# A change to a kernel

A Trainium2 kernel in raw Bass. Each change is traced through the code before it is run; then its result is given, and at the end why.

## The inputs

From the reference program:

~~~python
D_MODEL = 1024
BATCH = 1
SEQ = 1024
DEPTH = 1
DEC_BATCH = 8
DEC_SEQ = 4
PAST_LEN = 1024
PAGE_SIZE = 128
PLE_DIM = 256
GROUP_W = D_MODEL // 4
CONV_W = 3
POOL_WINDOWS = (2, 4, 8, 16)
POOL_GW = GROUP_W // len(POOL_WINDOWS)
POOL_BUF = max(POOL_WINDOWS) - 1
DSA_HEADS = 4
DSA_HD = GROUP_W // DSA_HEADS
IDX_HEADS = 8
IDX_HD = 64
IDX_SCALE = IDX_HEADS ** -0.5 * IDX_HD ** -0.5
TOPK_MAX = 256
DIFF_HEADS = 4
DIFF_VD = GROUP_W // DIFF_HEADS
DIFF_QD = DIFF_VD // 2
D_FF = 2816
Q_BLOCK = 128
EPS = 1e-6
SPLIT_SIZES = (GROUP_W, GROUP_W, GROUP_W,
               GROUP_W,
               DSA_HEADS * DSA_HD, DSA_HD, DSA_HD,
               IDX_HEADS * IDX_HD, IDX_HEADS, IDX_HD,
               DIFF_HEADS * 2 * DIFF_QD, DIFF_HEADS * 2 * DIFF_QD, DIFF_HEADS * DIFF_VD)
D_IN = sum(SPLIT_SIZES)
kernel_name = 'hymba_style_hybrid_decode_step'
~~~

The reference program's inputs, by name, type and shape:

~~~text
x_prompt: float32 [1, 1024, 1024]
x_sample: float32 [8, 4, 1024]
state_conv_a: float32 [1, 8, 2, 256]
state_pool: float32 [1, 8, 15, 256]
state_ffn: float32 [1, 8, 2, 2816]
cache_c_k: float32 [80, 1, 128, 64]
cache_c_v: float32 [80, 1, 128, 64]
cache_c_idx: float32 [80, 1, 128, 64]
cache_d_k: float32 [80, 1, 128, 4, 64]
cache_d_v: float32 [80, 1, 128, 4, 64]
page_table: int32 [8, 8]
p_prompt: float32 [1, 1, 1024, 256]
p_sample: float32 [1, 8, 4, 256]
norm_mix: float32 [1, 1024]
w_in: float32 [1, 1024, 2760]
conv_a: float32 [1, 3, 256]
pool_maps: float32 [1, 4, 64, 64]
pool_scale: float32 [1, 256]
diff_lambda: float32 [1, 4, 32]
diff_subln: float32 [1, 64]
w_out: float32 [1, 1024, 1024]
norm_ffn: float32 [1, 1024]
w_gate: float32 [1, 1024, 2816]
w_up: float32 [1, 1024, 2816]
conv_ffn: float32 [1, 3, 2816]
w_down: float32 [1, 2816, 1024]
norm_ple: float32 [1, 1024]
w_ple_gate: float32 [1, 1024, 1024]
w_ple: float32 [1, 256, 1024]
norm_final: float32 [1024]
~~~

## The kernel

This version passes the check below. Parts that the changes do not touch are left out, as marked.

~~~python
import math
from contextlib import ExitStack
import numpy as np
import concourse.bass as bass
from concourse import mybir
P = 128
D = 1024
KC = D // P
SEQ, DB, DT = 1024, 8, 4
NS = DB * DT
NT = SEQ + NS
QT = SEQ // P
PAST, PAGE = 1024, 128
NPG = PAST // PAGE
NK = PAST + NS
# ... lines 16 to 19 left out
HD = 64
# ... lines 21 to 30 left out
NBP = SEQ - NA
CB = NB // 2
# ... lines 33 to 40 left out
GB, PV, CQ, DQ = 0, 2, 4, 6
KC2, DK, GC, GH, CV, DV, KI2, QI = 0, 1, 3, 5, 5, 3, 7, 8
NZS = 12
TILES = list(range(TA, QT))
SC_AT = {i: sum((j + 1) * P for j in TILES if j < i) for i in TILES}
# ... lines 46 to 56 left out
FSPLIT = 12
# ... lines 58 to 63 left out
    at, out = 0, {}
# ... lines 65 to 75 left out
def ff_block(kind, f, half=0):
# ... lines 77 to 90 left out
    for kind in ("g", "u"):
# ... lines 92 to 122 left out
FIRST_Q = {q[4]: n for n, q in reversed(list(enumerate(QUANTA)))}
PROMPT = ("diff", "dsa")
ITEMS = [("none", 0, 0)] * 2
for kind in PROMPT:
# ... lines 127 to 149 left out
NU_A = 4
# ... lines 151 to 154 left out
        place = 4 * (u // 2) + u % 2
    else:
        v = u - NU_A
        place = 4 * (IDX_STEP + v // 6) + (0, 0, 1, 1, 2, 3)[v % 6]
# ... lines 159 to 165 left out
    for place, w in places:
# ... lines 167 to 204 left out
    kind, f, c = QUANTA[n][:3]
    last = limit(n + 2)
    if kind in ("pb", "out", "d"):
# ... lines 208 to 210 left out
        last = min(last, limit(down))
        at = put(FREE_AT, min(DONE[gate] + 1, limit(gate + 2)), gate)
        at = put(CONV_AT, min(at + 1, last), f)
        at = put(TANH_AT, min(at + 1, last), f)
        tanh_at = at
        at = put(MUL_AT, min(max(at, DONE[n] + 1), last), f)
# ... lines 217 to 220 left out
for s in range(NZ + 2, NFIRST):
    if s in SKIPPED:
        continue
    first = limit(FIRST_Q[s])
    at = put(HI_AT, min(DONE[LAST_Q[s - 3]] + 2, first), s)
# ... lines 226 to 272 left out
page_places(IDX_PAGES_AT, [(b, g) for g in range(NPG) for b in range(DB)], 4 * PROJ_END, 4 * SIDX_STEP - 4)
for j in range(DB // 2):
    own = [(j, b, g) for b in range(2) for g in range(NPG)]
    page_places(KEYS_AT, own, 4 * SDIFF[j - 1] + 1 if j else 4 * B_FIRST - 2, 4 * SDIFF[j] - 2)
    page_places(VALUES_AT, own, 4 * SDIFF[j - 1] + 10 if j else 4 * B_FIRST - 2, 4 * SDIFF[j] + 6)
for j in range(DB // 2):
    page_places(DSA_PAGES_AT, [(j, b, g) for b in range(2) for g in range(NPG)],
# ... lines 280 to 286 stand in the diff
for n in range(NN):
    if n >= 2 and ITEMS[n - 2][0] in ("sdiff", "sdsa"):
        USES.append(("so", n - 2))
    if ends_tile(n - 4):
# ... lines 291 to 300 stand in the diff
    u16, bf16 = mybir.dt.uint16, mybir.dt.bfloat16
    ALU, ACT, AX = mybir.AluOpType, mybir.ActivationFunctionType, mybir.AxisListType
    with ExitStack() as ctx:
        def sb(name, shape, dt=f32):
            return ctx.enter_context(nc.sbuf_tensor(name, shape, dt))
        def sem(name):
            return ctx.enter_context(nc.semaphore(name))
        AT_H = 0
        AT_XA = AT_H + KC * NT
        AT_XB = AT_XA + 2 * KC * NA
        AT_Z = AT_XB + 2 * KC * NB
        AT_W = AT_Z + NZS * NT
        AT_TN = AT_W + 6 * KC * P
        AT_TOK = AT_TN + 2720
# ... lines 315 to 317 left out
        def at(name, shape, word, dt=f32):
# ... lines 319 to 323 left out
        H = at("H", [P, KC, NT], AT_H)
# ... lines 325 to 328 left out
        Z = at("Z", [P, NZS, NT], AT_Z)
# ... lines 330 to 333 left out
        dtok, ctok = at("dtok", [P, QT + 1, 256], AT_TOK), at("ctok", [P, QT + 1, 72], AT_TOK + (QT + 1) * 256)
# ... lines 335 to 339 left out
        SC = at("SC", [P, SC_N], AT_XB)
# ... lines 341 to 344 left out
        JUNK = AT_XB + SC_N + 2 * SEQ + 6 * NA
        junk_b = at("junk_b", [P, NK], JUNK, u16)
        act_junk, ones_b = at("act_junk", [P, NK], JUNK + NK // 2, bf16), at("ones_b", [P, NK], JUNK + NK // 2, u16)
        od, osqs, omean, orstd = (at(name, [P, 64], JUNK + NK + 64 * a) for a, name in enumerate(("od", "osqs", "omean", "orstd")))
# ... lines 349 to 352 left out
        so_rows = at("so_rows", [P, 256], AT_XA + KC * NA + NPG * 256)
        qcz, qdz = at("qcz", [P, DB // 2, 32], AT_Z + KI2 * NT + 4096), at("qdz", [P, 2, DB, 32], AT_Z + KI2 * NT + 4224)
        so = at("so", [P, DB, 64], AT_Z + KI2 * NT + 4736)
        ge_a, gv_a = at("ge_a", [P, 2, NA + 2], AT_TN), at("gv_a", [P, 2, NA + 2], AT_TN + 2 * NA + 8)
        T1_b = at("T1_b", [P, NK], AT_TN + 4 * NA + 16, u16)
        ot, yt = at("ot", [P, 256], AT_TN + 2208), at("yt", [P, 256], AT_TN + 2464)
# ... lines 359 to 383 left out
        wcol, wcp = tiny[:, 0:2], tiny[:, 42:58]
# ... lines 385 to 392 left out
        eps = sb("eps", [P, 1])
        neghalf = sb("neghalf", [P, QT])
        subln = sb("subln", [P, 1])
        ps8 = ctx.enter_context(nc.psum_tensor("ps", [P, 8, 512], f32))
        spill = nc.dram_tensor("score_spill", (P, SC_N), f32, kind="Internal").ap()
        def c_(name, rows=P):
            at, n = CONST[name]
            return cst[0:rows, at:at + n]
        def early_(name, rows=P):
            at, n = EARLY[name]
            return early[0:rows, at:at + n]
        def p_(name):
            at, n = PARAM[name]
# ... lines 406 to 411 stand in the diff
        part_a, part_b = slice(0, NA), slice(NA, NT)
        class Chain:
# ... lines 414 to 441 left out
        def split_hi(act, slot, load_no):
            act.wait_ge(w_raw[slot], 16 * load_no)
            nc.scalar.activation(wh[:, slot], wr[:, slot], ACT.Copy).then_inc(w_hi, 1)
        def hi_of(act, s):
            split_hi(act, s % 3, s // 3 + 1)
        def split_lo(dve, s, slot):
            dve.wait_ge(w_hi, split_no(s) + 1)
            nc.vector.tensor_tensor(wl[:, slot], wr[:, slot], wh[:, slot].bitcast(f32), ALU.subtract).then_inc(w_lo, 1)
        def lo_of(dve, s):
            split_lo(dve, s, s % 3)
        def load_block(sp, block, slot):
            src = d["weights"][block] if type(block) is int else d["weights"][bass.ds(block, 1)].rearrange("o p k m -> p (o k) m")
            sp.dma_start(wr[:, slot], src).then_inc(w_raw[slot], 16)
        def three(t, w_at, x_at, k):
            return ((wh, wl, wh)[t])[:, w_at, k], (x_at[0], x_at[0], x_at[1])[t]
        class Norm:
# ... lines 458 to 470 left out
            def square(self, act, k):
                if k >= 3:
                    self.until(act, self.sum, k - 2)
                nc.scalar.activation(self.rows[0 if k == 0 else 1 + k % 2], self.src(k), ACT.Square).then_inc(self.sq, 1)
            def add(self, dve, k):
# ... lines 476 to 478 left out
                nc.vector.tensor_tensor(self.rows[0], self.rows[0], self.rows[1 + k % 2], ALU.add).then_inc(self.sum, 1)
# ... lines 480 to 484 left out
            def act_stat(self, act):
                self.until(act, self.stat, 1)
                last = nc.scalar.activation(stats[:, 0:self.full], self.sums[:, 0:self.full], ACT.Identity, bias=eps[:, :], scale=1.0 / D)
                if self.rest:
                    last = nc.scalar.activation(stats[0:NS, QT:QT + 1], self.sums[0:NS, self.full:self.full + 1], ACT.Identity,
                                                bias=eps[0:NS, :], scale=1.0 / D)
# ... lines 491 to 504 left out
                    last = nc.vector.tensor_scalar(diag_s[:, :], c_("ident", NS)[:, 0:NS], stats[0:NS, 10 + QT:11 + QT], None, ALU.mult)
# ... lines 506 to 519 left out
            def act_hi(self, act, k):
                self.until(act, self.xn, k + 1)
                nc.scalar.activation(self.split[0][:, k], self.rows[1 + k % 2], ACT.Copy).then_inc(self.hi, 1)
# ... lines 523 to 553 left out
        tr_mm, use_cp, pv_mm = sem("transposed"), sem("transposes_copied"), sem("values_product")
        ss_ready, head_rstd, yt_ready, o_read = sem("head_squares"), sem("head_rstd"), sem("tile_output"), sem("tile_read")
# ... lines 556 to 567 left out
        def real(n):
            return sum(item[0] != "none" for item in ITEMS[:max(n, 0)])
        def maps_of(n):
            return {"none": 0, "dsa": 1}.get(ITEMS[n][0], 2)
        def unit(n, m=0):
            return sum(maps_of(a) for a in range(n)) + m
        def tile_no(n):
            return sum(item[0] in PROMPT for item in ITEMS[:n]) // 4
        def diff_tiles(n):
            return sum(item[0] == "diff" for item in ITEMS[:n]) // 4
        def in_a(n):
            return n < A_END
        def logits(n, m=0):
            return (Pb_a if in_a(n) else Pb_b)[:, 2 if m else n % 2]
        def probs_t(n):
            return (PT_a if in_a(n) else PT_b)[:, n % 2]
# ... lines 584 to 591 left out
        def gate_up_a(f):
            slot = f % 8 if f < FSPLIT else low_slot(f)
# ... lines 594 to 596 left out
        def gate_up_split(f, high):
            slot = low_slot(f) + 2 * high
# ... lines 599 to 603 left out
        def pe_quantum(pe, n, j):
# ... lines 605 to 626 left out
            if kind == "d" and f >= QUADS:
                cols = slice(0, NA)
                chunk_no = FSPLIT + 2 * (f - QUADS) + k
                w, x = three(t, s % 3, (gate_up_split(chunk_no, True), gate_up_split(chunk_no, False)), 4 * k + c % 4)
            elif kind in ("g", "u") and f >= FSPLIT:
                cols = slice(0, NA)
                w, x = three(t, s % 3, (xl_a[:, k], xh_a[:, k]), k)
            elif kind == "d":
                cols = slice(0, NA)
                rows = 8 // count
                w, x = wr[:, s % 3, rows * j + c % rows], gate_up_a(4 * f + j)
            elif kind in ("g", "u"):
                cols = slice(0, NA)
                w, x = wr[:, s % 3, j], x_a[:, j]
            elif kind == "pb":
                cols = slice(0, CB)
                w, x = three(t, s % 3, (xh_b[:, k, c * CB:(c + 1) * CB], xl_b[:, k, c * CB:(c + 1) * CB]), k)
            else:
                cols = slice(0, NA)
# ... lines 646 to 666 left out
        def act_evacuate(act, n):
# ... lines 668 to 670 left out
            cols, w = (part_a, NA) if kind == "pa" else (slice(NA + c * CB, NA + (c + 1) * CB), CB)
            src = bank(6 + n % 2)[:, 0:w]
# ... lines 673 to 796 left out
        def dve_conv(dve, link, c, second):
            cols, w = (part_b, NBP) if second else (part_a, NA)
            first = cols.start
# ... lines 800 to 824 left out
            nc.vector.tensor_tensor(H[:, GB + c, first:first + w], H[:, GB + c, first:first + w], T[:, 0:w], ALU.mult).then_inc(conv_done, 1)
# ... lines 826 to 828 left out
        def dve_pool(dve, link, c, second):
            cols, w = (part_b, NBP) if second else (part_a, NA)
            first = cols.start
# ... lines 832 to 874 left out
                link(finish(0, A, 8))
                last = finish(1, E, 16)
# ... lines 877 to 885 stand in the diff
            if kind == "v":
                t = use[1]
# ... lines 888 to 908 stand in the diff
            act.wait_ge(tr_mm, TR_OF[use] + 1)
# ... lines 910 to 925 stand in the diff
            src = relu_a if u < NU_A else relu_b
            dst = SC_a[:, a:a + w] if u < NU_A else SC[:, SC_AT[i] + a:SC_AT[i] + a + w]
            return src[:, u % 2, :, 0:w], dst
# ... lines 929 to 941 left out
        def act_idx_unit(act, u):
# ... lines 943 to 949 left out
            nc.scalar.activation(idx_cols(u)[0], ps8[:, b:b + 2, 0:w], ACT.Relu, scale=IDX_SCALE).then_inc(idx_relu, 1)
        def dve_idx_unit(dve, link, u):
            i, a, w, p = UNITS[u]
            r, dst = idx_cols(u)
            diag = a + w == (i + 1) * P
            dve.wait_ge(idx_relu, u + 1)
            if u == 0:
                dve.wait_ge(use_cp, USE_OF["v", 2] + 1)
# ... lines 958 to 983 left out
        def dve_wsel(dve, link):
            dve.wait_ge(use_cp, USE_OF[("wcol",)] + 1)
            for g in range(2):
                link(nc.vector.tensor_tensor_reduce(out=small[:, 20:28], in0=wcp[:, 8 * g:8 * g + 8], in1=early_("hsel"), scale=1.0,
                                                    scalar=0.0, op0=ALU.mult, op1=ALU.add, accum_out=wcol[:, g:g + 1]))
                nc.vector.tensor_scalar(wsel[:, g], early_(f"sel{g}"), wcol[:, g:g + 1], None, ALU.mult).then_inc(wsel_set, 1)
        def pe_sidx(pe):
            for odd in range(2):
                pe.wait_ge(k_in[odd], 16 * NPG * DB // 2)
# ... lines 993 to 1016 left out
        def dve_sscore(dve):
# ... lines 1018 to 1020 left out
            nc.vector.tensor_tensor(SC[0:NS, SC_S + PAST:SC_N], bank(5)[0:NS, 128:128 + NS], c_("newmask", NS), ALU.add).then_inc(sscored, 1)
# ... lines 1022 to 1195 left out
            nc.vector.tensor_scalar(subln[:, :], p_("subln"), 1.0 - LAM_INIT, None, ALU.mult)
# ... lines 1197 to 1209 left out
        def pe_logits(pe, n):
# ... lines 1211 to 1234 left out
            elif kind == "sdiff":
                pe.wait_ge(copied, 2)
                pe.wait_ge(dk_in, 16 * 2 * NPG * (i + 1))
# ... lines 1238 to 1247 left out
            else:
                pe.wait_ge(c_in[i % 2], 16 * 4 * NPG * (i // 2 + 1))
                for m in range(2):
                    for half in range(1 if m else 2):
                        w = NS if m else 512
                        at = PAST * m + 512 * half
                        dst = flat(u + m)[0:32, half * 512:half * 512 + w]
                        keys = Z[:, KC2, SEQ:NT] if m else dsa_keys(i)[:, 512 * half:512 * half + 512]
                        nc.tensor.matmul(dst, qcz[:, i], keys, start=True, stop=False)
                        last = nc.tensor.matmul(dst, c_("rep", NS)[:, 32 * i:32 * i + 32], SC[0:NS, SC_S + at:SC_S + at + w],
                                                start=False, stop=True)
                    last.then_inc(qk_mm, 1)
        def pe_outputs(pe, n):
# ... lines 1261 to 1291 stand in the diff
            kind, i, h = ITEMS[n]
            if c >= chunks(n):
                return
# ... lines 1295 to 1324 stand in the diff
            for u in UNITS_AT.get(place, ()):
                pe_idx_unit(pe, u)
# ... lines 1327 to 1332 left out
            if place == NORM_AT + 2:
                pe.wait_ge(o_read, 2 * TA)
# ... lines 1335 to 1341 left out
            if p == 2:
                for use in MISC_AT.get(n, ()):
                    pe_misc(pe, use)
                if n:
                    pe_transposes(pe, n - 1, 0)
            if p == 3 and n:
# ... lines 1348 to 1353 stand in the diff
                return
            act.wait_ge(neg_max, real(n) + 1)
            prompt = kind in PROMPT
            rows, S = (P, (i + 1) * P) if prompt else (sample_rows(kind), NK)
            for m in range(maps_of(n) if prompt else 1):
                col = 2 * (n % 2) + m
                p = logits(n, m)[0:rows, 0:S]
                last = nc.scalar.activation(p, p, ACT.Exp, bias=nm[0:rows, col:col + 1], scale=SCALE[kind], accum_out=sm[0:rows, col:col + 1])
            last.then_inc(exp_done, 1)
        def act_sample(act, n):
            kind, i, h = ITEMS[n]
            if kind not in ("sdiff", "sdsa"):
# ... lines 1366 to 1374 stand in the diff
            last.then_inc(use_cp, 1)
        def act_sample_back(act, n):
# ... lines 1377 to 1383 stand in the diff
            kind, i, h = ITEMS[n]
# ... lines 1385 to 1391 stand in the diff
            if c >= chunks(n):
                return
# ... lines 1394 to 1411 stand in the diff
            for h in range(4):
                half = slice(HD * (h % 2), HD * (h % 2) + HD)
                for par in range(2):
                    last = nc.scalar.activation(qcz[HD * par:HD * par + HD, :, par * 16 + h * 4:par * 16 + h * 4 + 4],
                                                samples(H[half, CQ + h // 2])[:, par:DB:2], ACT.Copy)
# ... lines 1417 to 1423 left out
        def act_mix_a(act):
            act.wait_ge(use_cp, USE_OF["y", A_END - 1] + 1)
            act.wait_ge(use_cp, 1 + max(USE_OF["maps", c, 2] for c in range(2)))
            act.wait_ge(wsel_set, 2)
            act.wait_ge(conv_done, 4)
            for k in range(KC):
                nc.scalar.activation(xh_a[:, k], H[:, k, part_a], ACT.Copy).then_inc(y_hi_a, 1)
        def dve_mix_a(dve):
            for k in range(KC):
                dve.wait_ge(y_hi_a, k + 1)
                nc.vector.tensor_tensor(xl_a[:, k], H[:, k, part_a], xh_a[:, k].bitcast(f32), ALU.subtract).then_inc(y_lo_a, 1)
# ... lines 1435 to 1437 left out
        def act_mixers(act, place):
            n, p = divmod(place, 4)
            for u in UNITS_AT.get(place, ()):
                act_idx_unit(act, u)
# ... lines 1442 to 1447 stand in the diff
                if n >= 2:
                    act_sample(act, n - 2)
# ... lines 1450 to 1452 left out
            if p == 2:
                for use in MISC_AT.get(n, ()):
# ... lines 1455 to 1461 stand in the diff
                if n == MIX_STEP:
                    act_mix_a(act)
                if n == B_FIRST:
                    act_sample_copies(act)
            if p == 3 and n:
                act_transposed(act, n - 1, 1)
                if n >= 2 and ITEMS[n - 2][0] == "sdiff":
# ... lines 1469 to 1476 left out
        def dve_maxima(dve, link, n):
# ... lines 1478 to 1481 left out
            if chunks(n - 2):
                dve.wait_ge(tr_mm, TR_OF["tr", n - 2, chunks(n - 2) - 1] + 1)
            if real(n):
                dve.wait_ge(combined, real(n))
            for m in range(maps_of(n)):
                u = unit(n, m)
                dve.wait_ge(qk_mm, u + 1)
                src, top = flat(u), mx[:, c + m:c + m + 1]
# ... lines 1490 to 1511 left out
        def dve_finish(dve, link, n):
            kind, i, h = ITEMS[n]
            if kind == "none":
                return
            S, c, a = (i + 1) * P, 2 * (n % 2), 4 * (tile_no(n) % 2) + h
            dve.wait_ge(exp_done, real(n) + 1)
            if kind == "diff":
                nc.vector.reciprocal(rs4[:, a:a + 1], sm[:, c:c + 1])
                link(nc.vector.reciprocal(cf[:, c + 1:c + 2], sm[:, c + 1:c + 2]))
                link(nc.vector.scalar_tensor_tensor(cf[:, c + 1:c + 2], cf[:, c + 1:c + 2], sm[:, c:c + 1], small[:, 32:33], ALU.mult, ALU.mult))
                nc.vector.scalar_tensor_tensor(logits(n)[:, 0:S], logits(n, 1)[:, 0:S], cf[:, c + 1:c + 2], logits(n)[:, 0:S],
                                               ALU.mult, ALU.add).then_inc(combined, 1)
            elif kind == "dsa":
                nc.vector.reciprocal(rs4[:, a:a + 1], sm[:, c:c + 1]).then_inc(combined, 1)
            else:
                rows = sample_rows(kind)
                k = cf[0:rows, c:c + 1]
                link(nc.vector.reciprocal(k, sm[0:rows, c:c + 1]))
                if kind == "sdiff":
                    link(nc.vector.tensor_tensor(k, k, small[0:rows, 33:34], ALU.mult))
                nc.vector.tensor_scalar(logits(n)[0:rows, 0:NK], logits(n)[0:rows, 0:NK], k, None, ALU.mult).then_inc(combined, 1)
        def dve_tile(dve, link, n):
            if not ends_tile(n):
                return
            kind, i, h = ITEMS[n]
            tile = tile_no(n)
            dve.wait_ge(pv_mm, real(n) + 1)
            dve.wait_ge(combined, real(n) + 1)
            if tile:
# ... lines 1541 to 1547 stand in the diff
                nc.vector.tensor_tensor(heads(ot[:, :]), o, inverse, ALU.mult).then_inc(o_read, 1)
                dve.wait_ge(o_read, tile + 1)
                link(nc.vector.tensor_tensor(yt[:, :], ot[:, :], ot[:, :], ALU.mult))
                link(nc.vector.tensor_reduce(rs4[:, 8:12], heads(yt[:, :]), AX.X, ALU.add))
                nc.vector.tensor_scalar(rs4[:, 12:16], rs4[:, 8:12], 1.0 / HD, EPS, ALU.mult, ALU.add).then_inc(ss_ready, 1)
                dve.wait_ge(head_rstd, diff_tiles(n) + 1)
                nc.vector.tensor_tensor(heads(yt[:, :]), heads(ot[:, :]), rs4[:, 16:20].unsqueeze(2).to_broadcast([P, 4, HD]),
                                        ALU.mult).then_inc(yt_ready, 1)
            else:
                nc.vector.tensor_tensor(heads(ot[:, :]), o, inverse, ALU.mult).then_inc(o_read, 1)
                dve.wait_ge(o_read, tile + 1)
                nc.vector.tensor_copy(yt[:, :], ot[:, :]).then_inc(yt_ready, 1)
        def dve_sdiff_sum(dve, chain):
            last = max(n for n, item in enumerate(ITEMS) if item[0] == "sdiff")
            dve.wait_ge(use_cp, USE_OF["sot", last] + 1)
# ... lines 1563 to 1569 left out
            nc.vector.tensor_tensor(osqs[:, :], od[:, :], od[:, :], ALU.mult).then_inc(dsq, 1)
        def pool_sdiff(pool):
            pool.wait_ge(use_cp, USE_OF[("dsum",)] + 1)
            nc.gpsimd.tensor_tensor(orstd[:, :], omean[:, :], neghalf[:, 0:1].to_broadcast([P, 64]), ALU.pow).then_inc(drstd, 1)
# ... lines 1574 to 1579 left out
        def dve_mixers(dve, chain, place):
            link = chain.link
            n, p = divmod(place, 4)
            for u in UNITS_AT.get(place, ()):
                dve_idx_unit(dve, link, u)
            if n == SIDX_STEP and p == 3:
                dve_sscore(dve)
            if p == 0:
                if n >= 3:
                    dve_tile(dve, link, n - 3)
                dve_maxima(dve, link, n)
                if n == 1:
                    dve_lambda(dve, link)
                if n in CONVB_STEP:
                    dve_conv(dve, link, CONVB_STEP[n], True)
                if n in POOLB_STEP:
                    dve_pool(dve, link, POOLB_STEP[n], True)
            if p == 1:
                dve_stage(dve, link, n, 1)
                if n == WCOL_STEP + 1:
                    dve_wsel(dve, link)
            if p == 2:
                dve_stage(dve, link, n, 2)
                if n == MIX_STEP:
                    dve_mix_a(dve)
                if n == B_FIRST:
                    dve.wait_ge(sidx_mm, 1)
                    nc.vector.memset(qcz[:, :, :], 0.0)
                    nc.vector.memset(qdz[:, :, :, :], 0.0).then_inc(zeroed, 1)
                if n == SDIFF_TAIL:
                    dve_sdiff_sum(dve, chain)
# ... lines 1611 to 1618 stand in the diff
            if place == NORM_AT + 1:
                norm_ffn_a.dve_diag(dve)
# ... lines 1621 to 1627 left out
        STORES = [("c_k", Z[0:HD, KC2], "ka", 0), ("c_idx", Z[0:HD, KI2], "ka", 0), ("c_v", Z[0:HD, CV], "cv", 0)]
        STORES += [("d_v", Z[:, DV + j], "dv", j) for j in range(2)] + [("d_k", Z[:, DK + j], "dk", j) for j in range(2)]
        LAST_UNIT_AT = {max(p for p, us in UNITS_AT.items() if TILE_UNITS[i] - 1 in us): j for j, i in enumerate(TILES)}
        SEARCHED_AT = [4 * n + p for (n, p), s in B_STAGE_AT.items() if s == "found"][0]
        def pool_spill(pool, j):
            at, S, rows = arrays_b[j]
            pool.dma_start(spill[0:rows, at:at + S], SC[0:rows, at:at + S]).then_inc((sc_saved if j < NTOP - 1 else ssc_saved)[0], 16)
        def pool_mixers(pool, place):
            n, p = divmod(place, 4)
            if p == 0 and ends_tile(n - 3) and ITEMS[n - 3][0] == "diff":
                pool.wait_ge(ss_ready, diff_tiles(n - 3) + 1)
                nc.gpsimd.tensor_tensor(rs4[:, 16:20], rs4[:, 12:16], neghalf[:, 0:4], ALU.pow).then_inc(head_rstd, 1)
            for name, src, block_name, j in STORES:
                if place == pos_after(block_name, j) + 1:
                    pool.wait_ge(evac, NZ + 2 * PROJ.index((block_name, j)) + 2)
                    pool.dma_start(d[name][j] if name[0] == "d" else d[name], src).then_inc(outs_stored, 16)
            if place == 4 * MIX_STEP + 2:
                for k in range(KC):
                    pool.wait_ge(y_lo_a, k + 1)
                    pool.dma_start(H[:, k, part_a], d["xT"][k, :, part_a]).then_inc(x_again_a, 16)
# ... lines 1648 to 1746 left out
        def product_b(pe, first_bank, slot, ready=None):
            order = [(k, c) for k in range(KC) for c in range(2)] if ready else [(k, c) for c in range(2) for k in range(KC)]
            for k, c in order:
                if ready and c == 0:
                    ready(k)
                cols = slice(c * CB, (c + 1) * CB)
# ... lines 1753 to 1756 left out
        def act_mix_b(act):
            act.wait_ge(dy, 2)
            act.wait_ge(use_cp, len(USES))
            for k in range(KC):
                if k == 2:
                    hi_of(act, OB)
                nc.scalar.activation(xh_b[:, k], H[:, k, part_b], ACT.Copy).then_inc(y_hi_b, 1)
# ... lines 1764 to 1882 left out
        def pe_gate_up(pe, g, s):
            for q in range(2):
                f, n, slot = 2 * g + q, gate_block(g, q, s), gate_slot(q, s)
                first = s == 0 and q == 0
# ... lines 1887 to 1901 left out
        def pe_down(pe, g, s):
# ... lines 1903 to 1905 left out
            for m in range(KC):
                if m % 4 == 0:
                    pe.wait_ge(w_lo, split_no(down_block(g, s)) + m // 4 + 1)
                slot = (down_slot(s) + m // 4) % 3
                for c in range(2):
# ... lines 1911 to 1913 left out
                    for q in range(2):
                        cols = slice(c * CB, (c + 1) * CB)
# ... lines 1916 to 1920 left out
        def act_gate_up(act, g, s):
            for q in range(2):
                f, slot = 2 * g + q, gate_slot(q, s)
# ... lines 1924 to 1943 left out
        def act_down(act, g, s):
            slot = down_slot(s)
# ... lines 1946 to 1949 left out
        def dve_gate_up(dve, chain, g, s):
            link = chain.link
            for q in range(2):
                f, n, slot = 2 * g + q, gate_block(g, q, s), gate_slot(q, s)
# ... lines 1954 to 1983 left out
        def dve_down(dve, g, s):
            for m in range(KC):
# ... lines 1986 to 1989 left out
                for c in range(2):
# ... lines 1991 to 1994 left out
                    cols = H[:, m, NA + c * CB:NA + (c + 1) * CB]
# ... lines 1996 to 2077 left out
        def pe_ple_b(pe):
            pe.wait_ge(p_lo, 4)
            norm_ple_b.until(pe, norm_ple_b.std, 1)
            for m in range(KC):
# ... lines 2082 to 2084 left out
                for c in range(2):
# ... lines 2086 to 2088 left out
                    for q in range(2):
                        cols = slice(c * CB, (c + 1) * CB)
# ... lines 2091 to 2171 left out
        def dve_gate_a(dve, link, m):
# ... lines 2173 to 2175 left out
            nc.vector.tensor_tensor(H[:, m, part_a], H[:, m, part_a], SG_a[:, m % 2], ALU.add).then_inc(h_ple_a, 1)
        def dve_tail(dve, link):
# ... lines 2178 to 2196 left out
            for m in range(KC):
# ... lines 2198 to 2201 left out
                nc.vector.tensor_tensor(H[:, m, part_b], H[:, m, part_b], SG_b[:, m % 2], ALU.add).then_inc(h_ple, 1)
# ... lines 2203 to 2219 left out
        def _(sp):
            for k in range(KC):
                sp.dma_start(H[:, k, part_a], d["xT"][k, :, part_a]).then_inc(x_loaded[k // 2], 16)
            for n in range(3):
                load_block(sp, n, n)
            for k in range(KC):
                sp.dma_start(H[:, k, part_b], d["xT"][k, :, part_b]).then_inc(xb_loaded[k // 2], 16)
# ... lines 2227 to 2234 left out
        def _(pool):
# ... lines 2236 to 2248 left out
            for k in range(KC):
                pool.wait_ge(y_lo_b, k + 1)
                pool.dma_start(H[:, k, part_b], d["xT"][k, :, part_b]).then_inc(x_again_b[k // 4], 16)
# ... lines 2252 to 2262 left out
        def _(act):
# ... lines 2264 to 2274 left out
            act_first_projection(act)
            for place in range(NPOS):
# ... lines 2277 to 2282 stand in the diff
            act_tail(act)
        @block.vector
        def _(dve):
            nc.vector.memset(eps[:, :], EPS)
# ... lines 2287 to 2312 left out
        def _(pe):
            pe.wait_ge(ones_set, 1)
            norm_a.pe_sums(pe)
            norm_a.pe_bcast(pe)
            pe_first_projection(pe)
# ... lines 2318 to 2323 stand in the diff
def weight_blocks(w_in, w_out, w_gate, w_up, w_down, w_ple, w_ple_gate):
    def rows(w):
        return w.reshape(KC, P, P).transpose(1, 0, 2)
    out = []
    for name, j in PROJ:
        w = np.concatenate([w_in[:, a:a + n] for a, n in COLS_OF[name](j)], axis=1)
        out.append(rows(np.pad(w, ((0, 0), (0, P - w.shape[1])))))
# ... lines 2331 to 2351 left out
        at, n = CONST[name]
# ... lines 2353 to 2381 left out
def early_constants(i):
    c = np.zeros((P, EARLY_N), np.float32)
    def put(name, a):
        at, n = EARLY[name]
# ... lines 2386 to 2392 left out
    maps = np.zeros((P, 2, P), np.float32)
# ... lines 2394 to 2404 left out
        at, n = PARAM[name]
# ... lines 2406 to 2413 left out
    put("subln", np.tile(i["diff_subln"][0], 2)[:, None])
# ... lines 2415 to 2466 left out
~~~

## The check

Each version is built for the chip and then run in the instruction-level simulator with its race detector on. The run must end, and the outputs must be finite and agree with the reference within bounds. A version can fail by a data race, a semaphore race, a deadlock, NaN or inf, wrong values, a read of memory that it has not written, or a refusal by the build. The simulator fills memory that was never written with NaN and refuses most reads of bytes that still belong to an earlier tile.

## Change 1, to the kernel above

~~~diff
--- before.py
+++ after.py
@@ -280,7 +280,10 @@
                 4 * (SDSA[j - 2] if j >= 2 else SDIFF[-1]) + 10, 4 * SDSA[j] - 3)
 def chunks(n):
     kind, i, h = ITEMS[n]
-    return {"none": 0, "sdiff": 2, "sdsa": 1}.get(kind, (i + 4) // 4)
+    return {"none": 0, "sdiff": 2, "sdsa": 1}.get(kind, 1 if i < 4 else 2 if i < 6 else 3)
+def blocks(n, c):
+    i = ITEMS[n][1]
+    return range(*((0, min(4, i + 1)), (4, min(6, i + 1)), (6, i + 1))[c])
 def ends_tile(n):
     return 0 <= n < NN and ITEMS[n][0] in PROMPT and ITEMS[n][2] == 3
 USES = []
@@ -291,10 +294,15 @@
         USES.append(("y", n - 4))
     USES += MISC_AT.get(n, [])
     if n >= 1:
-        USES += [("tr", n - 1, c) for c in range(chunks(n - 1))]
+        USES += [("tr", n - 1, c) for c in range(min(2, chunks(n - 1)))]
     if n >= 2 and ITEMS[n - 2][0] == "sdiff":
         USES.append(("sot", n - 2))
+    if n >= 1 and chunks(n - 1) == 3:
+        USES.append(("tr", n - 1, 2))
 USE_OF = {use: k for k, use in enumerate(USES)}
+def narrow(use):
+    return use[0] in ("so", "y", "wcol", "dsum") or use[0] == "tr" and use[2] == 1
+BEFORE = {use: max((j for j in range(k) if narrow(USES[j]) == narrow(use)), default=-1) for k, use in enumerate(USES)}
 TR_OF = {use: sum(a[0] != "so" for a in USES[:k]) for k, use in enumerate(USES)}
 def build(nc, d):
     f32, f32r, i32 = mybir.dt.float32, mybir.dt.float32r, mybir.dt.int32
@@ -406,6 +414,8 @@
             return par[:, at:at + n]
         def bank(j):
             return ps8[:, j]
+        def use_at(use):
+            return ps8[:, 5, 256:512] if narrow(use) else ps8[:, 4]
         def flat(u, rows=slice(0, P)):
             return ps8[rows, 2 * (u % 2):2 * (u % 2) + 2].rearrange("p a b -> p (a b)")
         samples = lambda a: a[:, SEQ:NT].rearrange("p (b t) -> p b t", t=DT)
@@ -877,9 +887,8 @@
             last.then_inc(pool_done, 1)
             dve.wait_ge(pool_done, 2 * second + c + 1)
         def pe_use(pe, use):
-            k = USE_OF[use]
-            if k:
-                pe.wait_ge(use_cp, k)
+            if BEFORE[use] >= 0:
+                pe.wait_ge(use_cp, BEFORE[use] + 1)
         def pe_misc(pe, use):
             pe_use(pe, use)
             kind = use[0]
@@ -888,21 +897,21 @@
                 w, cols = (P, slice(t * P, t * P + P)) if t < QT else (NS, slice(SEQ, NT))
                 pe.wait_ge(evac, NZ if t < TA else NZ + 2 * PROJ.index(("dv", 1)) + 2)
                 for j, slot in enumerate((DV, DV + 1, CV)):
-                    last = nc.tensor.transpose(bank(4)[0:w, j * P:(j + 1) * P], Z[:, slot, cols], c_("ident"))
+                    last = nc.tensor.transpose(use_at(use)[0:w, j * P:(j + 1) * P], Z[:, slot, cols], c_("ident"))
             if kind == "maps":
                 c, half = use[1:]
                 pe.wait_ge(s_early, 16)
                 pe.wait_ge(pool_done, c + 1 if half == 0 else c + 3)
                 cols = part_a if half == 0 else slice(NA + (half - 1) * CB, NA + half * CB)
                 w = cols.stop - cols.start
-                last = nc.tensor.matmul(bank(4)[:, 0:w], early_("maps")[:, c * P:(c + 1) * P], H[:, PV + c, cols], start=True, stop=True)
+                last = nc.tensor.matmul(use_at(use)[:, 0:w], early_("maps")[:, c * P:(c + 1) * P], H[:, PV + c, cols], start=True, stop=True)
             if kind == "wcol":
                 pe.wait_ge(s_early, 16)
                 for g in range(2):
-                    last = nc.tensor.matmul(bank(4)[:, 8 * g:8 * g + 8], early_(f"e{g}", NS), ctok[0:NS, QT, HD:HD + 8], start=True, stop=True)
+                    last = nc.tensor.matmul(use_at(use)[:, 8 * g:8 * g + 8], early_(f"e{g}", NS), ctok[0:NS, QT, HD:HD + 8], start=True, stop=True)
             if kind == "dsum":
                 pe.wait_ge(dsq, 1)
-                last = nc.tensor.matmul(bank(4)[:, 0:64], c_("headones"), osqs[:, :], start=True, stop=True)
+                last = nc.tensor.matmul(use_at(use)[:, 0:64], c_("headones"), osqs[:, :], start=True, stop=True)
             last.then_inc(tr_mm, 1)
         def act_misc(act, use):
             kind = use[0]
@@ -910,16 +919,16 @@
             if kind == "v":
                 t = use[1]
                 w = P if t < QT else NS
-                nc.scalar.activation(dtok[0:w, t], bank(4)[0:w, 0:256], ACT.Copy)
-                last = nc.scalar.activation(ctok[0:w, t], bank(4)[0:w, 256:328], ACT.Copy)
+                nc.scalar.activation(dtok[0:w, t], use_at(use)[0:w, 0:256], ACT.Copy)
+                last = nc.scalar.activation(ctok[0:w, t], use_at(use)[0:w, 256:328], ACT.Copy)
             if kind == "maps":
                 c, half = use[1:]
                 cols = part_a if half == 0 else slice(NA + (half - 1) * CB, NA + half * CB)
-                last = nc.scalar.activation(H[:, PV + c, cols], bank(4)[:, 0:cols.stop - cols.start], ACT.Copy, scale=p_("pool_scale")[:, c:c + 1])
+                last = nc.scalar.activation(H[:, PV + c, cols], use_at(use)[:, 0:cols.stop - cols.start], ACT.Copy, scale=p_("pool_scale")[:, c:c + 1])
             if kind == "wcol":
-                last = nc.scalar.activation(wcp, bank(4)[:, 0:16], ACT.Copy)
+                last = nc.scalar.activation(wcp, use_at(use)[:, 0:16], ACT.Copy)
             if kind == "dsum":
-                last = nc.scalar.activation(omean[:, :], bank(4)[:, 0:64], ACT.Identity, bias=eps[:, :], scale=1.0 / HD)
+                last = nc.scalar.activation(omean[:, :], use_at(use)[:, 0:64], ACT.Identity, bias=eps[:, :], scale=1.0 / HD)
             last.then_inc(use_cp, 1)
         def idx_cols(u):
             i, a, w, p = UNITS[u]
@@ -1261,31 +1270,34 @@
             kind, i, h = ITEMS[n]
             if kind == "none":
                 return
-            pe.wait_ge(use_cp, USE_OF["tr", n, chunks(n) - 1] + 1)
             pt = probs_t(n)
             if kind in PROMPT:
                 tile = tile_no(n)
                 if h == 0 and tile:
                     pe.wait_ge(o_read, tile)
                 for b in range(i + 1):
+                    for c in range(chunks(n)):
+                        if b == blocks(n, c)[0]:
+                            pe.wait_ge(use_cp, USE_OF["tr", n, c] + 1)
                     v = dtok[:, b, HD * h:HD * h + HD] if kind == "diff" else ctok[:, b, 0:HD]
-                    at = 256 * (tile % 2) + HD * h
-                    last = nc.tensor.matmul(bank(5)[:, at:at + HD], pt[:, b * P:(b + 1) * P], v, start=b == 0, stop=b == i)
+                    last = nc.tensor.matmul(bank(5)[:, HD * h:HD * h + HD], pt[:, b * P:(b + 1) * P], v, start=b == 0, stop=b == i)
             else:
+                pe.wait_ge(use_cp, USE_OF["tr", n, chunks(n) - 1] + 1)
                 pe_use(pe, ("so", n))
+                so_at = use_at(("so", n))
                 if kind == "sdiff":
                     pe.wait_ge(dv_in, 16 * 2 * NPG * (i + 1))
                     for g in range(NPG + 1):
                         rows = P if g < NPG else NS
                         for b in range(2):
                             v = pair_values[b][:, g] if g < NPG else dtok[0:NS, QT, 0:256]
-                            last = nc.tensor.matmul(bank(4)[32 * b:32 * b + 32, 0:256], pt[0:rows, g * 64 + 32 * b:g * 64 + 32 * b + 32], v,
+                            last = nc.tensor.matmul(so_at[32 * b:32 * b + 32, 0:256], pt[0:rows, g * 64 + 32 * b:g * 64 + 32 * b + 32], v,
                                                     start=g == 0, stop=g == NPG)
                 for c in range(2 if kind == "sdsa" else 0):
                     for g in range(NPG + 1):
                         rows = P if g < NPG else NS
                         v = dsa_values(i, c)[:, g] if g < NPG else ctok[0:NS, QT, 0:HD]
-                        out, p = bank(4)[0:HD, c * 16:c * 16 + 16], pt[0:rows, g * 32 + c * 16:g * 32 + c * 16 + 16]
+                        out, p = so_at[0:HD, c * 16:c * 16 + 16], pt[0:rows, g * 32 + c * 16:g * 32 + c * 16 + 16]
                         last = nc.tensor.matmul(out, v, p, start=g == 0, stop=g == NPG)
             last.then_inc(pv_mm, 1)
         def pe_transposes(pe, n, c):
@@ -1295,30 +1307,31 @@
             if c == 0:
                 pe.wait_ge(combined, real(n) + 1)
             pe_use(pe, ("tr", n, c))
+            dst = use_at(("tr", n, c))
             if kind in PROMPT:
-                for b in range(4 * c, min(4 * c + 4, i + 1)):
-                    last = nc.tensor.transpose(bank(4)[:, (b % 4) * P:(b % 4 + 1) * P], logits(n)[:, b * P:(b + 1) * P], c_("ident"))
+                for at, b in enumerate(blocks(n, c)):
+                    last = nc.tensor.transpose(dst[:, at * P:(at + 1) * P], logits(n)[:, b * P:(b + 1) * P], c_("ident"))
             elif kind == "sdiff":
                 for g in (range(5, NPG + 1) if c else range(5)):
                     w = P if g < NPG else NS
-                    last = nc.tensor.transpose(bank(4)[0:w, (g - 5 * c) * 64:(g - 5 * c) * 64 + 64], logits(n)[0:64, g * P:g * P + w],
+                    last = nc.tensor.transpose(dst[0:w, (g - 5 * c) * 64:(g - 5 * c) * 64 + 64], logits(n)[0:64, g * P:g * P + w],
                                                c_("ident", 64)[:, 0:64])
             else:
                 for g in range(NPG + 1):
                     w = P if g < NPG else NS
-                    last = nc.tensor.transpose(bank(4)[0:w, g * 32:g * 32 + 32], logits(n)[0:32, g * P:g * P + w], c_("ident", 32)[:, 0:32])
+                    last = nc.tensor.transpose(dst[0:w, g * 32:g * 32 + 32], logits(n)[0:32, g * P:g * P + w], c_("ident", 32)[:, 0:32])
             last.then_inc(tr_mm, 1)
         def pe_sample_back(pe, n):
             pe_use(pe, ("sot", n))
             for c in range(2):
-                last = nc.tensor.transpose(bank(4)[:, 64 * c:64 * c + 64], so_rows[0:64, c * P:(c + 1) * P], c_("ident", 64)[:, 0:64])
+                last = nc.tensor.transpose(use_at(("sot", n))[:, 64 * c:64 * c + 64], so_rows[0:64, c * P:(c + 1) * P], c_("ident", 64)[:, 0:64])
             last.then_inc(tr_mm, 1)
         def pe_tile(pe, n):
             if ends_tile(n):
                 pe.wait_ge(yt_ready, tile_no(n) + 1)
                 pe_use(pe, ("y", n))
                 for j in range(2):
-                    last = nc.tensor.transpose(bank(4)[:, j * P:(j + 1) * P], yt[:, j * P:(j + 1) * P], c_("ident"))
+                    last = nc.tensor.transpose(use_at(("y", n))[:, j * P:(j + 1) * P], yt[:, j * P:(j + 1) * P], c_("ident"))
                 last.then_inc(tr_mm, 1)
         def pe_mixers(pe, place):
             n, p = divmod(place, 4)
@@ -1348,6 +1361,8 @@
                 pe_transposes(pe, n - 1, 1)
                 if n >= 2 and ITEMS[n - 2][0] == "sdiff":
                     pe_sample_back(pe, n - 2)
+        def third_chunk(n):
+            return n >= 1 and chunks(n - 1) == 3
         def act_exp(act, n):
             kind, i, h = ITEMS[n]
             if kind == "none":
@@ -1366,9 +1381,9 @@
                 return
             act.wait_ge(pv_mm, real(n) + 1)
             if kind == "sdiff":
-                last = nc.scalar.activation(so_rows[0:64, :], bank(4)[0:64, 0:256], ACT.Copy)
+                last = nc.scalar.activation(so_rows[0:64, :], use_at(("so", n))[0:64, 0:256], ACT.Copy)
             else:
-                o = bank(4)[0:HD, 0:32].rearrange("p (b h t) -> p h b t", b=2, h=4)
+                o = use_at(("so", n))[0:HD, 0:32].rearrange("p (b h t) -> p h b t", b=2, h=4)
                 for h in range(4):
                     half = slice(HD * (h % 2), HD * (h % 2) + HD)
                     last = nc.scalar.activation(samples(H[half, CQ + h // 2])[:, 2 * i:2 * i + 2], o[:, h], ACT.Copy)
@@ -1377,7 +1392,7 @@
             i = ITEMS[n][1]
             act.wait_ge(tr_mm, TR_OF["sot", n] + 1)
             nc.scalar.activation(so[:, 2 * i:2 * i + 2].rearrange("p b (c r) -> p c b r", c=2),
-                                 bank(4)[:, 0:128].rearrange("p (c b r) -> p c b r", c=2, b=2), ACT.Copy).then_inc(use_cp, 1)
+                                 use_at(("sot", n))[:, 0:128].rearrange("p (c b r) -> p c b r", c=2, b=2), ACT.Copy).then_inc(use_cp, 1)
         def act_tile(act, n):
             if not ends_tile(n):
                 return
@@ -1385,7 +1400,7 @@
             act.wait_ge(tr_mm, TR_OF["y", n] + 1)
             for j in range(2):
                 dst = H[:, (DQ if kind == "diff" else CQ) + j, i * P:(i + 1) * P]
-                last = nc.scalar.activation(dst, bank(4)[:, j * P:(j + 1) * P], ACT.Copy, scale=subln[:, :] if kind == "diff" else 1.0)
+                last = nc.scalar.activation(dst, use_at(("y", n))[:, j * P:(j + 1) * P], ACT.Copy, scale=subln[:, :] if kind == "diff" else 1.0)
             last.then_inc(use_cp, 1)
         def act_transposed(act, n, c):
             kind, i, h = ITEMS[n]
@@ -1394,18 +1409,18 @@
             act.wait_ge(tr_mm, TR_OF["tr", n, c] + 1)
             if c == 0 and real(n - 1):
                 act.wait_ge(pv_mm, real(n - 1))
-            pt = probs_t(n)
+            pt, src = probs_t(n), use_at(("tr", n, c))
             if kind in PROMPT:
-                w = min(4, i + 1 - 4 * c) * P
-                last = nc.scalar.activation(pt[:, 4 * c * P:4 * c * P + w], bank(4)[:, 0:w], ACT.Copy)
+                first, w = blocks(n, c)[0] * P, len(blocks(n, c)) * P
+                last = nc.scalar.activation(pt[:, first:first + w], src[:, 0:w], ACT.Copy)
             elif kind == "sdiff" and c == 0:
-                last = nc.scalar.activation(pt[:, 0:320], bank(4)[:, 0:320], ACT.Copy)
+                last = nc.scalar.activation(pt[:, 0:320], src[:, 0:320], ACT.Copy)
             elif kind == "sdiff":
-                nc.scalar.activation(pt[:, 320:512], bank(4)[:, 0:192], ACT.Copy)
-                last = nc.scalar.activation(pt[0:NS, 512:576], bank(4)[0:NS, 192:256], ACT.Copy)
+                nc.scalar.activation(pt[:, 320:512], src[:, 0:192], ACT.Copy)
+                last = nc.scalar.activation(pt[0:NS, 512:576], src[0:NS, 192:256], ACT.Copy)
             else:
-                nc.scalar.activation(pt[:, 0:NPG * 32], bank(4)[:, 0:NPG * 32], ACT.Copy)
-                last = nc.scalar.activation(pt[0:NS, NPG * 32:NPG * 32 + 32], bank(4)[0:NS, NPG * 32:NPG * 32 + 32], ACT.Copy)
+                nc.scalar.activation(pt[:, 0:NPG * 32], src[:, 0:NPG * 32], ACT.Copy)
+                last = nc.scalar.activation(pt[0:NS, NPG * 32:NPG * 32 + 32], src[0:NS, NPG * 32:NPG * 32 + 32], ACT.Copy)
             last.then_inc(use_cp, 1)
         def act_sample_copies(act):
             act.wait_ge(zeroed, 1)
@@ -1442,6 +1457,7 @@
             if n == SIDX_STEP and p == 1:
                 act_sidx(act)
             if p == 0:
+                act_exp(act, n)
                 if n == 1:
                     act_lambda(act)
             if p == 1:
@@ -1455,7 +1471,6 @@
                     act_misc(act, use)
                 if n:
                     act_transposed(act, n - 1, 0)
-                act_exp(act, n)
                 act_stage(act, n, 2)
                 if n == QIS_STEP:
                     act_idx_samples(act)
@@ -1541,7 +1556,7 @@
                 before = max(k for k in range(n) if ends_tile(k))
                 dve.wait_ge(tr_mm, TR_OF["y", before] + 1)
             heads = lambda x: x.rearrange("p (h d) -> p h d", d=HD)
-            o = heads(bank(5)[:, 256 * (tile % 2):256 * (tile % 2) + 256])
+            o = heads(bank(5)[:, 0:256])
             a = 4 * (tile % 2)
             inverse = rs4[:, a:a + 4].unsqueeze(2).to_broadcast([P, 4, HD])
             if kind == "diff":
@@ -1611,8 +1626,8 @@
                 if n == SDIFF_OUT:
                     dve_sdiff_out(dve)
             if p == 3:
+                dve_finish(dve, link, n)
                 dve_stage(dve, link, n, 3)
-                dve_finish(dve, link, n)
             for m in range(1, KC):
                 if place == sq_place(m) + 1:
                     norm_ffn_a.add(dve, m)
@@ -2277,6 +2292,8 @@
                 act_free(act, place)
                 act_mixers(act, place)
                 act_dense(act, place)
+                if place % 4 == 3 and third_chunk(place // 4):
+                    act_transposed(act, place // 4 - 1, 2)
             act_mix_b(act)
             act_out(act)
             groups(act, lambda g, s: act_gate_up(act, g, s), lambda g, s: act_down(act, g, s))
@@ -2318,6 +2335,8 @@
             for place in range(NPOS):
                 pe_mixers(pe, place)
                 pe_dense(pe, place)
+                if place % 4 == 3 and third_chunk(place // 4):
+                    pe_transposes(pe, place // 4 - 1, 2)
             pe_out(pe)
             groups(pe, lambda g, s: pe_gate_up(pe, g, s), lambda g, s: pe_down(pe, g, s))
             pe_tail(pe)
~~~

### Trace

1. The diff, hunk by hunk.
- `chunks`: prompt tiles get 1, 2 or 3 chunks; `blocks(n, c)` splits them 4/2/2.
- `USES`: chunk 2 is listed last in its step; `narrow` and `BEFORE` are new.
- `use_at`: narrow uses go to `ps8[:, 5, 256:512]`, the rest to bank 4.
- `pe_use`: waits on `use_cp` only for the previous use of the same class.
- `pe_misc`, `act_misc`: "wcol" and "dsum" move to bank 5.
- `pe_outputs`: `use_cp` wait per chunk; prompt output always at `bank(5)[:, HD*h:HD*h+HD]`; "so" moves to bank 5.
- `pe_transposes`, `pe_sample_back`, `pe_tile`: chunk 1 and "y" move to bank 5; "sot" stays in bank 4.
- `act_sample`, `act_sample_back`, `act_tile`, `act_transposed`: reads follow `use_at`.
- `act_mixers`: `act_exp(act, n)` moves from p == 2 to p == 0.
- `dve_tile`: `o` is `bank(5)[:, 0:256]`.
- `dve_mixers`: `dve_finish` precedes `dve_stage` at p == 3.
- ACT and PE loops: chunk 2 is issued after the dense work of p == 3.

2. Shapes. i = 0: `range(0, 1)`. i = 5: 0..3, then 4..5. i = 7: 0..3, 4..5, 6..7. Does a narrow use exceed 256 columns? Chunk 1 has at most 2·128 = 256; sdiff chunk 1 has 4·64 = 256; "so" 256; "y" 256; "wcol" 16; "dsum" 64. All fit. PSUM is written by TensorE and read by ACT in f32, which is legal.

3. Counts. At p == 3 both engines issue chunk 1, "sot", then chunk 2, which matches the new `USES`. `tr_mm` and `use_cp` therefore count in list order. `dve_maxima` waits on `TR_OF["tr", n - 2, chunks(n - 2) - 1] + 1`; that chunk 2 is issued at place 4(n−1)+3, before place 4n. The counts agree.

4. Written-bits. The Trainium skill, "PSUM — Partial Sum Buffer", states that a starting matmul clears the bits of the whole bank on its quadrants. Does a narrow write land inside a prompt group `b = 0..i`? The group is issued contiguously on PE, and the new waits insert no matmul. The sdiff "so" groups use partitions 0..31 and 32..63, which are different quadrants. No sum is broken.

5. Does the `act_exp` move deadlock? `act_exp(act, n)` waits `neg_max >= real(n) + 1` from `dve_maxima(n)` at DVE place 4n. That waits on `tr_mm` for item n−2, `combined` for n−1 and `qk_mm` for n, and comes after `dve_tile(n - 3)`, which waits on `pv_mm` for n−3 and `tr_mm` for the earlier "y". ACT has copied every use of step n−1 before place 4n, so the `pe_use` waits behind those are met. `USES` puts ("so", n−2) first in step n, and `act_sample(act, n - 2)` sits at p == 1. So `pe_outputs(n - 2)` belongs to step n, and the copies that `pe_outputs(n - 3)` needed are no later than step n−2. The place of `pe_logits` is left out (lines 1327 to 1341), as are lines 1490 to 1511. No cycle appears in the printed lines. Does exp overwrite logits in use? `neg_max` follows the `tr_mm` wait for n−2 and `combined` for n−1, which covers the slots `n % 2` and 2.

6. Bank 5 columns 0:256 reused by every tile. `pe.wait_ge(o_read, tile)` at `h == 0 and tile` holds tile T's first matmul until `dve_tile` has read tile T−1. For tile 1, `o_read >= 1` comes from tile 0's `tensor_tensor(heads(ot), o, inverse)`. With n = 4a+3 the last head, the next `pe_outputs(n+1)` is in step n+3, and `dve_tile(n)` is at place 4(n+3). That wait closes the overwrite.

7. Bank 4 after the `pe_use` change. Each wide use waits for the copy of the previous wide use. All bank 4 accesses printed are PE writes and ACT reads of uses, so they stay serial.

8. Bank 5 now holds three parties: PE, ACT on 256:512 and DVE on 0:256. The same skill page states that two engines on one bank and quadrant collide even on disjoint columns, reads included, and that guarding must be by bank. Before the change ACT read no printed part of bank 5, and PE wrote its other half only after `o_read`.

9. Prompt run, i = 7, item m = n−2, steps n−1 and n. PE at place 4(n−1)+3 writes chunk 1 into bank 5 256:512, all 128 partitions, and chunk 2 into bank 4. In step n, `pe_outputs(m)` at b = 0 waits only `USE_OF["tr", m, 0] + 1`, then writes `bank(5)[:, HD*h:HD*h+HD]` for b = 0..3. ACT's `act_transposed(m, 1)` reads `src[:, 0:256]` in bank 5. Is that read finished first? The wait for `USE_OF["tr", m, 1] + 1` comes only at b = 4. Chunk 2's `pe_use` waits for `BEFORE`, the last wide use, which, where no "sot" stands between, is chunk 0, not chunk 1. For i = 4 or 5 there is no chunk 2, and the gap is the same. The old line `pe.wait_ge(use_cp, USE_OF["tr", n, chunks(n) - 1] + 1)` covered every chunk, and it is gone for prompts.

10. Could another wait cover step 9? If `pe_dense` at that place waits on an evacuation from `act_dense`, which ACT issues after `act_mixers`, an order might follow. Those lines are left out. The printed lines give no order between the PE write to bank 5 0:256 and the ACT read of bank 5 256:512.

11. DVE against PE. `dve_tile(n - 3)` at place 4n reads `bank(5)[:, 0:256]` after `pv_mm >= real(n-3) + 1`, raised in step n−1 by `pe_outputs(n - 3)`. PE goes on to place 4(n−1)+3 and writes chunk 1 of item n−2 into bank 5 256:512, when that item has i ≥ 4. Its waits are `use_cp` for the previous narrow use; none is on `o_read`. DVE reaches place 4n after `dve_finish(n - 1)`, which waits `exp_done` for n−1, now raised at ACT place 4(n−1), early. The `tr_mm` wait in `dve_tile` names the earlier tile's "y", and the wait in `dve_maxima` comes after `dve_tile`. So the DVE read and the PE transposes on bank 5 are unordered in the printed lines.

12. DVE against ACT. The same DVE read and `act_transposed(act, n - 2, 1)`, at ACT place 4(n−1)+3, both read bank 5. `dve_tile` has no printed `use_cp` wait. This is a second unordered pair on the same bank and quadrants.

13. Remaining places. `dve_sscore` reads `bank(5)[0:NS, 128:128 + NS]`, now inside the only output half; its waits (lines 1018 to 1020) and the writer are left out. Swapping `dve_finish` and `dve_stage` changes no count; `dve_stage` is left out. Every `use_at` read is written under the same use before its `tr_mm` or `pv_mm` wait, so no unwritten read arises. No space grows.

14. Weighing. Shapes, counts and written-bits close, and no deadlock shows. Steps 9, 11 and 12 each leave two engines on bank 5 with no ordering semaphore. The bytes are disjoint, so the fault is a bank conflict; it is first met at the first prompt tile with a second chunk. A wait in the omitted dense code could close step 9, but steps 11 and 12 would need further waits. The forecast is a data race on PSUM bank 5.

Verdict before the run: it fails with a data race (chance of passing: 22 in 100).

### Result

The version failed with a data race.

~~~text
PsumBankConflict: PSUM bank conflict (core 0): DVE READ(ps) and the earlier Activation READ(ps) both use PSUM bank 5, partitions 0-31, and nothing orders them: the earlier instruction is Activation instruction #396 and engine DVE is only synchronized with Activation instructions through #393.
Prior Instruction I-5678 : ACT Activation out=[dt.float32@PT_b_75_set+1536:[[2048, 32], [1, 64]]] in=[dt.float32@ps_set+3008:[[4096, 32], [1, 64]], 0, 1, 0] func=ActivationFunctionType.Copy  update:S[transposes_copied]++1
Current Instruction I-8669 : DVE TensorTensor wait:S[transposed]>=46 out=[dt.float32@ot_101_set:[[256, 128], [1, 256]]] in=[dt.float32@ps_set+2560:[[4096, 128], [1, 256]], dt.float32@tiny_set+18:[[60, 128], [1, 4], [0, 64]]] op=AluOpType.mult  update:S[tile_read]++1
~~~

## Trying a fix

Step 12 found this: the DVE read at `ps_set+2560` is `dve_tile`'s, and ACT #396 at `ps_set+3008` is an sdiff chunk 1 copy, columns 448:512 of bank 5. DVE knows ACT only through #393. Steps 9 and 11 are to be closed as well.

~~~diff
--- before.py
+++ after.py
@@ -302,5 +302,5 @@
 USE_OF = {use: k for k, use in enumerate(USES)}
 def narrow(use):
-    return use[0] in ("so", "y", "wcol", "dsum") or use[0] == "tr" and use[2] == 1
+    return use[0] in ("so", "y") or use[0] == "tr" and use[2] == 1 and not ends_tile(use[1] - 1)
 BEFORE = {use: max((j for j in range(k) if narrow(USES[j]) == narrow(use)), default=-1) for k, use in enumerate(USES)}
 TR_OF = {use: sum(a[0] != "so" for a in USES[:k]) for k, use in enumerate(USES)}
@@ -1278,5 +1278,5 @@
                 for b in range(i + 1):
                     for c in range(chunks(n)):
-                        if b == blocks(n, c)[0]:
+                        if b == (0 if narrow(("tr", n, c)) else blocks(n, c)[0]):
                             pe.wait_ge(use_cp, USE_OF["tr", n, c] + 1)
                     v = dtok[:, b, HD * h:HD * h + HD] if kind == "diff" else ctok[:, b, 0:HD]
@@ -1284,4 +1284,6 @@
             else:
                 pe.wait_ge(use_cp, USE_OF["tr", n, chunks(n) - 1] + 1)
+                if tile_no(n):
+                    pe.wait_ge(o_read, tile_no(n))
                 pe_use(pe, ("so", n))
                 so_at = use_at(("so", n))
~~~

Prompt products now follow narrow copies from b = 0 on, so PE writes b = 0..3 in bank 5 only after ACT's chunk 1 read. Chunk 1 directly after a tile's end uses bank 4, as do "wcol" and "dsum", whose steps are unprinted; "so" waits on `o_read`, like the next prompt tile. Counts stay unchanged. Left-out sample-index and norm accesses to bank 5 could still conflict or overwrite a tile now kept in columns 0:256, so passing is about even. Chance of passing: 50 in 100.

The patched version passed the check.

The run confirms that the patched version holds bank 5 in order in the check; it was not run on a chip. It cures the fault. `pv_mm` covers only the narrow copies of items up to the tile's last. An sdiff product waited for its own copies before the patch too, so the reported copy came from an item after the tile's last. What keeps such a copy apart from the read is bank 4 for the item directly after the tile and, for later items, the `o_read` wait; the second half rests on the place of `pe_outputs`, which is left out. The patch gives up some overlap: chunk 1 directly after a tile's end goes back to bank 4, as do "wcol" and "dsum", and products wait for a narrow chunk 1 at b = 0. No run tested those moves or the `o_read` wait alone, so the need for each is unproven.

## Why change 1 failed

The rule is that of the Trainium skill, "PSUM — Partial Sum Buffer": two engines that access one bank and quadrant at the same time collide, read against read and on disjoint columns included. Before the change the chunk 1 copy read bank 4, which kept it off DVE's bank.

By that page a chip raises `PSUM_COLLISION`, and colliding readers mostly get wrong data when the reads overlap in time (not run).

The trace in hindsight. Step 12 decided it, on step 8's bank rule: it named the `dve_tile` read and `act_transposed(act, n - 2, 1)` as unordered in bank 5.

Step 14 is false in "it is first met at the first prompt tile with a second chunk": the reported copy belongs to an sdiff item, a kind that steps 11 and 12 did not name.

The PE pairs of steps 9 and 11 were not reported, so whether a left-out wait orders them stays open. The patched version closes both gaps in printed lines: the first by the wait at b = 0, the second by sending chunk 1 directly after a tile's end to bank 4. The first result settles that no left-out wait orders the reported pair of reads; it does not settle step 12 for the prompt items.

Steps 5, 10 and 13 rested on left-out lines; step 5 inferred the step of `pe_outputs` from `USES`. Step 6's "n = 4a+3" is not given by the printed lines, where `ITEMS` starts with two "none" items; its `o_read` argument does not need it.

To carry over. When a change moves a PSUM use into spare columns of a bank that another engine reads or writes, list every pair of engines on that bank and quadrant, read with read included. Find a semaphore chain for each pair, for every kind of item that takes the moved path.
